# A change to a kernel

A Trainium2 kernel in raw Bass. Each change is traced through the code before it is run; then its result is given, and at the end why.

## The inputs

From the reference program:

~~~python
D_MODEL = 1024
BATCH = 1
SEQ = 256
DEPTH = 1
BRANCH_W = D_MODEL // 2
POOL_WINDOWS = (2, 4, 8, 16)
N_POOL_GROUPS = len(POOL_WINDOWS)
POOL_GROUP_W = BRANCH_W // N_POOL_GROUPS
DILATED_GROUPS = ((128, 1), (512, 4), (2048, 16))
N_ATT_GROUPS = len(DILATED_GROUPS)
HEAD_DIM = 64
HEADS_PER_GROUP = BRANCH_W // HEAD_DIM
N_ATT_HEADS = N_ATT_GROUPS * HEADS_PER_GROUP
QKV_W = N_ATT_HEADS * HEAD_DIM
Q_BLOCK = 128
NUM_BUCKETS = 32
MAX_DISTANCE = 1024
IN_W = 2 * BRANCH_W + 3 * QKV_W + BRANCH_W + 2 * D_MODEL
RMS_EPS = 1e-6
NEG_INF = -1e30
DEPTH_2 = 2
N_MIXERS = 2
N_CONV_LAYERS = (DEPTH_2 + N_MIXERS - 1) // N_MIXERS
N_ATTN_LAYERS = DEPTH_2 // N_MIXERS
CONV_WIDTH = 3
N_HEADS = 16
N_KV_HEADS = 4
HEAD_DIM_2 = D_MODEL // N_HEADS
GROUP = N_HEADS // N_KV_HEADS
WINDOW = 128
BLOCK = 128
NEG_INF_2 = -1e30
N_BUCKETS = 32
MAX_DISTANCE_2 = 128
PEER_HEADS = 8
N_KEYS = 128
N_EXPERTS = N_KEYS * N_KEYS
PEER_TOPK = 16
QUERY_DIM = 256
SUB_DIM = QUERY_DIM // 2
def setup_inputs(seed=0):
    out = dict(first_inputs(seed))
    for name, value in second_inputs(seed + 1).items():
        if name != "x":
            out[name + "_2"] = value
    return out
def setup_inputs(seed=0):
    import zlib
    import numpy as np
    out = dict(_drawn_inputs(seed))
    spreads = {}
    factors = {'b_gate': 8.0,
     'attn_norm_g_2': 8.0,
     'attn_sink_2': 8.0,
     'rel_bias_2': 8.0,
     'ffn_norm_g_2': 8.0,
     'peer_w_q_2': 3.716,
     'peer_subkeys_2': 3.732,
     'peer_u_2': 4.127,
     'peer_v_2': 3.7,
     'final_norm_g_2': 2.873}
    for name, (base, spread) in spreads.items():
        noise = np.random.default_rng([zlib.crc32(name.encode()), seed]).standard_normal(out[name].shape)
        drawn = base * np.exp(spread * noise) if base else spread * noise
        out[name] = __import__('jax').numpy.asarray(drawn.astype(out[name].dtype))
    for name, factor in factors.items():
        out[name] = (out[name] * factor).astype(out[name].dtype)
    return out
~~~

## The kernel

This version passes the check below. Parts that the changes do not touch are left out, as marked.

~~~python
from contextlib import ExitStack
import numpy as np
import concourse.bass as bass
from concourse import mybir
F32 = mybir.dt.float32
U32 = mybir.dt.uint32
ALU = mybir.AluOpType
ACT = mybir.ActivationFunctionType
AX_X = mybir.AxisListType.X
P = 128
SEQ = 256
D = 1024
TILES = SEQ // P
KC = D // P
EPS = 1e-6
MASKED = -1e30
ONE = 1
LOWEST = -3e38
BRANCH = 512
A_IN, A_GATE, Q1, K1, V1, B_GATE, G_LOG = 0, 512, 1024, 2560, 4096, 5632, 6144
GROUPS = ((128, 1), (512, 4), (2048, 16))
NG = len(GROUPS)
HEADS1 = 8
HD = 64
POOL_GROUPS = 4
REL = 512
HANKEL = 384
HEADS2 = 16
WINDOW2 = 128
PEER_HEADS = 8
NKEYS = 128
TOPK = 16
EXPERTS = NKEYS * NKEYS
UNITS = PEER_HEADS * TILES
HALF = TOPK // 2
PF_NORM, PF_CONV, PF_ATT, PF_POOL, PF_BG, PF_CW = 0, 8, 16, 24, 28, 44
PF_ALL = 68
C_ID, C_REV, C_INV, C_IOTA = 0, 128, 256, 1280
C_ALL = 1296
FILLS = ([3] * 4 + [1] * 14, [3] * 4 + [1] * 9, [3] * 4 + [1] + [2] * 2 + [1] * 6)
QUERY_FILLS = (((2, 9), (0, 11)), ((2, 12), (0, 15)))
def landed_value(b, use):
    return 16 * sum(FILLS[b][:use + 1])
def buckets(rel, far):
    n = np.abs(rel)
    nf = np.maximum(n, 1).astype(np.float32)
    large = 8 + (np.log(nf / np.float32(8)) / np.float32(np.log(far / 8)) * np.float32(8)).astype(np.int32)
    return np.where(rel > 0, 16, 0) + np.where(n < 8, n, np.minimum(large, 15))
def bucket_table():
    rel = np.arange(REL) - (SEQ - 1)
    inside = np.abs(rel) < SEQ
    rows = []
    for window, dil in GROUPS:
        rows.append(np.where(inside & (rel % dil == 0) & (np.abs(rel) <= window // 2), buckets(rel, 1024), 32))
    rows.append(np.where(inside & (np.abs(rel) <= WINDOW2), buckets(rel, 128), 32))
    return (np.arange(33)[:, None] == np.concatenate(rows)[None, :]).astype(np.float32)
def constants():
    c = np.zeros((P, C_ALL), np.float32)
    c[:, C_ID:C_ID + P] = np.eye(P)
    c[:, C_REV:C_REV + P] = np.eye(P)[::-1]
    pos = np.arange(SEQ)
    for g in range(POOL_GROUPS):
        half = 1 << g
        count = np.minimum(pos + half - 1, SEQ - 1) - np.maximum(pos - half, 0) + 1
        c[:, C_INV + g * SEQ:C_INV + (g + 1) * SEQ] = np.float32(1) / count.astype(np.float32)
    c[:, C_IOTA:C_IOTA + TOPK] = np.arange(TOPK)
    return c
def build(nc, A, out):
    with ExitStack() as ctx:
        def sb(name, shape, dt=F32):
            return ctx.enter_context(nc.sbuf_tensor(name, shape, dt))
        def sem(name):
            return ctx.enter_context(nc.semaphore(name))
        bias_rows1 = nc.dram_tensor("bias_rows1", [HEADS1, NG, REL], F32)
        bias_rows2 = nc.dram_tensor("bias_rows2", [HEADS2, REL], F32)
        ps = [ctx.enter_context(nc.psum_tensor(f"ps{i}", [P, 1024], F32)) for i in range(4)]
        psA, psB, psC, psD = ps
        wbuf = sb("wbuf", [P, 3, KC, 512])
        x = sb("x", [P, TILES, D])
        xn = sb("xn", [P, TILES, D])
        hT = sb("hT", [P, KC, SEQ])
        gain_row = sb("gain_row", [P, D])
        pf = sb("pf", [P, PF_ALL])
        const = sb("const", [P, C_ALL])
        rb = sb("rb", [P, 24 + HEADS2])
        sinks = sb("sinks", [P, HEADS2])
# ... lines 87 to 90 left out
        small = sb("small", [P, 64])
        arena = sb("arena", [P, 30720])
        ident = const[:, C_ID:C_ID + P]
        reverse = const[:, C_REV:C_REV + P]
        inv_count = const[:, C_INV:C_INV + 4 * SEQ].rearrange("p (g t) -> p g t", g=4)
        iota16 = const[:, C_IOTA:C_IOTA + TOPK]
        def at(first, *shape):
            n = int(np.prod(shape))
            v = arena[:, first:first + n]
            if len(shape) == 2:
                v = v.rearrange("p (a b) -> p a b", a=shape[0])
            elif len(shape) == 3:
                v = v.rearrange("p (a b c) -> p a b c", a=shape[0], b=shape[1])
            return v
        hank1 = at(0, 24, HANKEL)
        qz = at(9216, 2, NG, SEQ)
        kT = at(10752, NG, SEQ)
        v1 = at(11520, TILES, NG * P)
# ... lines 109 to 111 left out
        bucket = at(16384, 4 * REL)
        row1 = at(18432, NG, REL)
        row2 = at(19968, REL)
        PAD = 8
        uT = at(16384, 4, SEQ + 2 * PAD)
        win2 = at(17472, 4, SEQ + 2 * PAD)
        win4 = at(18560, 4, SEQ + 2 * PAD)
# ... lines 119 to 136 left out
        pqT = at(16384, 4, SEQ)
        scores = at(17408, TILES, 4, NKEYS)
# ... lines 139 to 153 left out
        coef = at(24112, 2, TOPK)
        SUBK = 28672
        subk = at(SUBK, 16, NKEYS)
        hank2 = at(0, HEADS2, HANKEL)
        qz2 = at(6144, 8, SEQ)
        kT2 = at(8192, 2 * SEQ)
        v2 = at(8704, TILES, 256)
# ... lines 161 to 163 left out
        zeros = at(28544, P)
# ... lines 165 to 171 left out
        zeros_ready = sem("zeros_ready")
        rows_done = sem("rows_done")
        rows_copied = sem("rows_copied")
        rows_stored = sem("rows_stored")
        hank1_loaded = sem("hank1_loaded")
        hank2_loaded = sem("hank2_loaded")
        gain_loaded = sem("gain_loaded")
        subk_loaded = sem("subk_loaded")
        wpool_loaded = sem("wpool_loaded")
        w_landed = [sem(f"w_landed{b}") for b in range(3)]
        chunk_done = [sem(f"chunk_done{b}") for b in range(3)]
# ... lines 183 to 196 left out
        exp1_done = sem("exp1_done")
# ... lines 198 to 216 left out
        sc2_done = sem("sc2_done")
# ... lines 218 to 223 left out
        pq_copied = sem("pq_copied")
        keys_done = sem("keys_done")
        scores_ready = sem("scores_ready")
        topk_done = sem("topk_done")
        gate_exp = sem("gate_exp")
        expert_ready = sem("expert_ready")
        u_landed = [sem(f"u_landed{e}") for e in range(HALF)]
# ... lines 231 to 243 left out
        def cols(w, first, n):
            return w.rearrange("(k p) c -> p k c", p=P)[:, :, first:first + n]
# ... lines 246 to 259 left out
            def load(b, use, src):
                sp.wait_ge(chunk_done[b], ONE + use)
                sp.dma_start(wbuf[:, b], src).then_inc(w_landed[b], 16)
# ... lines 263 to 282 left out
            def load_queries(layer):
                (b, use), (b1, use1) = QUERY_FILLS[layer]
                load(b, use, cols(A["peer_w_q_2"][layer], 0, 512))
                for c in range(3):
                    load(b1, use1 + c, cols(A["peer_w_q_2"][layer], (c + 1) * 512, 512))
# ... lines 288 to 307 left out
        def _(pool):
            for s in counts_from_one:
                pool.sem_inc(s, ONE)
            nc.gpsimd.memset(rb[:], MASKED).then_inc(rb_cleared, 1)
            pool.wait_ge(rb_cleared, 1)
            pool.dma_start(rb[0:32, 0:24], A["rel_bias"]).then_inc(rb_loaded, 16)
            pool.dma_start(rb[0:32, 24:40], A["rel_bias_2"]).then_inc(rb_loaded, 16)
            pool.dma_start(sinks[:], A["attn_sink_2"][0].partition_broadcast(P)).then_inc(sinks_loaded, 16)
            nc.gpsimd.memset(qz[:], 0.0).then_inc(pads_zero, 1)
            pool.wait_ge(rows_copied, 2)
            pool.dma_start(bias_rows1.ap(), row1[0:HEADS1]).then_inc(rows_stored, 16)
            pool.dma_start(bias_rows2.ap(), row2[0:HEADS2]).then_inc(rows_stored, 16)
            pool.wait_ge(rows_stored, 32)
            pool.dma_start(hank1, bass.AP(bias_rows1, 0, [[1, P], [REL, HEADS1 * NG], [1, HANKEL]])).then_inc(hank1_loaded, 16)
            nc.gpsimd.memset(uT[:], 0.0).then_inc(pads_zero, 1)
            pool.wait_ge(att1_done, ONE + 16)
            pool.dma_start(wpool, A["w_pool"][0].rearrange("g c d -> c g d")).then_inc(wpool_loaded, 16)
            nc.gpsimd.memset(cu[:], 0.0).then_inc(pads_zero, 1)
            def gathers(layer):
                def half(unit, t, b):
                    n = unit * 2 + b
                    pool.wait_ge(dots_done, ONE + n)
                    pool.sem_inc(pool_waited, 1)
                    for e in range(HALF):
                        idx = expert[:, t, b * HALF + e:b * HALF + e + 1]
                        pool.indirect_dma_start(uring[:, e], None, A["peer_u_2"],
                                                bass.IndirectOffsetOnAxis(ap=idx, axis=0)).then_inc(u_landed[e], 16)
                    pool.wait_ge(v_used, ONE + n)
                    pool.sem_inc(pool_waited, 1)
                    for e in range(HALF):
                        idx = expert[:, t, b * HALF + e:b * HALF + e + 1]
                        pool.indirect_dma_start(vring[:, e], None, A["peer_v_2"],
                                                bass.IndirectOffsetOnAxis(ap=idx, axis=0)).then_inc(v_landed[e], 16)
                with pool.Fori(0, PEER_HEADS) as h:
                    for t in range(TILES):
                        unit = h * TILES + (UNITS * layer + t)
                        pool.wait_ge(expert_ready, unit + 1)
                        for b in range(2):
                            half(unit, t, b)
            gathers(0)
            pool.wait_ge(x_added, 6)
            pool.dma_start(hank2, bass.AP(bias_rows2, 0, [[1, P], [REL, HEADS2], [1, HANKEL]])).then_inc(hank2_loaded, 16)
            nc.gpsimd.memset(qz2[:], 0.0).then_inc(pads_zero, 1)
            gathers(1)
        @block.scalar
        def _(act):
            def norm(k, junk_free=None):
                for t in range(TILES):
                    nc.scalar.activation(xn[:, t], x[:, t], ACT.Square, accum_out=sumsq[:, t:t + 1]).then_inc(sumsq_done, 1)
                act.wait_ge(meansq_done, k + 1)
                nc.scalar.activation(root[:], meansq[:], ACT.Sqrt).then_inc(root_done, 1)
            def turned_out(n, gain):
                for bank in (0, 2):
                    act.wait_ge(turned, 4 * n + bank + 1)
                    for c in (2 * bank, 2 * bank + 1):
                        src = ps[bank // 2][:, (c % 4) * SEQ:(c % 4 + 1) * SEQ]
                        if gain is None:
                            last = nc.scalar.activation(hT[:, c], src, ACT.Copy)
                        else:
                            last = nc.scalar.activation(hT[:, c], src, ACT.Copy, scale=pf[:, gain + c:gain + c + 1])
                    last.then_inc(turned_act, 1)
# ... lines 369 to 385 left out
                def exp(u):
                    act.wait_ge(max1_done, i * 4 + u + 1)
                    act.wait_ge(probT1_done, ONE + i * 4 + max(u - 1, 0))
                    nc.scalar.activation(prob1[:, u % 2], ps[2 + u % 2][:, 0:768], ACT.Exp, bias=small[:, u:u + 1],
                                         accum_out=small[:, 4 + u:5 + u]).then_inc(exp1_done, 1)
# ... lines 391 to 420 left out
            def peer(layer):
# ... lines 422 to 424 left out
                def queries_out(chunk, b, use):
                    act.wait_ge(chunk_done[b], use + (ONE + 1))
                    act.wait_ge(keys_done, chunk + ONE)
                    nc.scalar.activation(pqT[:], psC[:].rearrange("p (m t) -> p m t", m=4), ACT.Copy).then_inc(pq_copied, 1)
                def scores_out(chunk):
                    act.wait_ge(keys_done, chunk + (ONE + 1))
                    act.wait_ge(topk_done, chunk * 4 + ONE)
                    nc.scalar.activation(scores[:].rearrange("p t s n -> p (t s n)"), psD[:], ACT.Copy).then_inc(scores_ready, 1)
                def softmax_exp(unit, t):
                    act.wait_ge(topk_done, unit + (ONE + 1))
                    nc.scalar.activation(gate_e, sel_v, ACT.Exp, bias=small[:, 8:9], accum_out=small[:, 9:10]).then_inc(gate_exp, 1)
                def mix(unit, t, b):
                    n = unit * 2 + b
                    e0 = b * HALF
                    act.wait_ge(dots_done, ONE + n + 1)
                    nc.scalar.activation(act_e[:, t, e0:e0 + HALF], dot[:, t, e0:e0 + HALF], ACT.Gelu).then_inc(gelu_done, 1)
                    act.wait_ge(coef_done, n + 1)
                    act.wait_ge(v_used, ONE + unit * 2)
                    for e in range(HALF):
                        nc.scalar.activation(diag[:, b, e], ident, ACT.Copy, scale=coef[:, t, e0 + e:e0 + e + 1])\
                            .then_inc(diag_done, 1)
                base = UNITS * layer
                first, (b1, use1) = QUERY_FILLS[layer]
                def chunk(c, last):
                    for k in range(4):
                        unit = c * 4 + (base + k)
                        if k == 3 and not last:
                            scores_out(c + (4 * layer + 1))
                        mix(unit, k % 2, 0)
                        if k < 3 or not last:
                            softmax_exp(unit + 1, 1 - k % 2)
                        mix(unit, k % 2, 1)
                        if k == 2 and not last:
                            queries_out(c + (4 * layer + 1), b1, c + use1)
                queries_out(4 * layer, *first)
                scores_out(4 * layer)
                softmax_exp(base, 0)
                with act.Fori(0, 3) as c:
                    chunk(c, False)
# ... lines 464 to 468 left out
            turned_out(3, PF_ATT)
            act.wait_ge(chunk_done[1], ONE + 12)
            nc.scalar.activation(kT2, psC[:, 0:512], ACT.Copy).then_inc(kv2_copied, 1)
            act.wait_ge(pads_zero, 4)
            with act.Fori(0, 2) as c:
                act.wait_ge(chunk_done[2], ONE + c + 11)
                act.wait_ge(sc2_done, ONE + c * 16)
                for i in range(8):
# ... lines 477 to 491 left out
        def _(pe):
            mm = nc.tensor.matmul
            def turn(n, src):
                for bank in range(4):
                    for c in (2 * bank, 2 * bank + 1):
                        for t in range(TILES):
                            last = nc.tensor.transpose(ps[bank // 2][:, (c % 4) * SEQ + t * P:(c % 4) * SEQ + (t + 1) * P],
                                                       src[:, t, c * P:(c + 1) * P], ident)
                    last.then_inc(turned, 1)
            def turned_in(n):
                pe.wait_ge(turned_act, 2 * n + 2)
                pe.wait_ge(turned_dve, 2 * n + 2)
            def columns(dst, b, use, src=hT, k0=0, k1=KC, count=True):
                pe.wait_ge(w_landed[b], landed_value(b, use))
                for m in range(4):
                    for k in range(k0, k1):
                        last = mm(dst[:, m * SEQ:(m + 1) * SEQ], wbuf[:, b, k, m * P:(m + 1) * P], src[:, k - k0],
                                  start=(k == k0), stop=(k == k1 - 1))
                if count:
                    last.then_inc(chunk_done[b], 1)
            def rows(dst, b, use, src):
                pe.wait_ge(w_landed[b], landed_value(b, use))
                for t in range(TILES):
                    for k in range(KC):
                        last = mm(dst[:, t * 512:(t + 1) * 512], src[:, k, t * P:(t + 1) * P], wbuf[:, b, k],
                                  start=(k == 0), stop=(k == KC - 1))
                last.then_inc(chunk_done[b], 1)
            pe.wait_ge(const_loaded, 32)
            pe.wait_ge(rb_loaded, 32)
# ... lines 521 to 526 left out
            turn(0, xn)
            turned_in(0)
            pe.wait_ge(rows_copied, 2)
            pe.wait_ge(hank1_loaded, 16)
            with pe.Fori(0, HEADS1 // 2) as i:
                def project(dst, b):
                    pe.wait_ge(w_landed[b], i * 48 + 48)
                    for g in range(NG):
                        for k in range(KC):
                            last = mm(dst[:, g * SEQ:(g + 1) * SEQ], wbuf[:, b, k, g * P:(g + 1) * P], hT[:, k],
                                      start=(k == 0), stop=(k == KC - 1))
                    last.then_inc(chunk_done[b], 1)
                def score(u):
                    a, t, dst = u // 2, u % 2, ps[2 + u % 2]
                    pe.wait_ge(exp1_done, ONE + i * 4 + max(u - 1, 0))
                    for g in range(NG):
                        mm(dst[:, g * SEQ:(g + 1) * SEQ], qz[:, a, g, t * P:(t + 1) * P], kT[:, g], start=True, stop=False)
                        last = mm(dst[:, g * SEQ:(g + 1) * SEQ], reverse,
                                  arena[:, bass.ds(i * (6 * HANKEL) + ((a * NG + g) * HANKEL + P * (1 - t)), SEQ)],
                                  start=False, stop=True)
                    last.then_inc(sc1_done, 1)
                def turn_probs(u):
                    pe.wait_ge(exp1_done, ONE + i * 4 + u + 1)
                    pe.wait_ge(probT1_copied, ONE + i * 4 + u)
                    for m in range(6):
                        last = nc.tensor.transpose(psB[:, m * P:(m + 1) * P], prob1[:, u % 2, m * P:(m + 1) * P], ident)
                    last.then_inc(probT1_done, 1)
                def times_v(u):
                    a = u // 2
                    pe.wait_ge(probT1_copied, ONE + i * 4 + u + 1)
                    pe.wait_ge(att1_done, ONE + i * 4 + max(u - 1, 0))
                    for m in range(6):
                        g, kt = m // 2, m % 2
                        last = mm(psA[:, (u % 2) * 512:(u % 2) * 512 + HD], probT1[:, u % 2, m],
                                  v1[:, kt, g * P + a * HD:g * P + a * HD + HD], start=(m == 0), stop=(m == 5))
                    last.then_inc(av1_done, 1)
# ... lines 563 to 633 left out
            def peer(layer):
# ... lines 635 to 637 left out
                turn(2 + 3 * layer, xn)
                turned_in(2 + 3 * layer)
                (b0, use0), (b1, use1) = QUERY_FILLS[layer]
                columns(psC, b0, use0)
                def keys(chunk):
                    pe.wait_ge(pq_copied, chunk + 1)
                    pe.wait_ge(scores_ready, chunk) if not isinstance(chunk, int) or chunk else None
                    for t in range(TILES):
                        for m in range(4):
                            last = mm(psD[:, t * 512 + m * NKEYS:t * 512 + (m + 1) * NKEYS], pqT[:, m, t * P:(t + 1) * P],
                                      next_keys(chunk, m), start=True, stop=True)
                    last.then_inc(keys_done, 1)
                def next_keys(chunk, m):
                    c = chunk - 4 * layer
                    return subk[:, m] if isinstance(c, int) else arena[:, bass.ds(c * (4 * NKEYS) + (SUBK + m * NKEYS), NKEYS)]
                pe.wait_ge(subk_loaded, 16 * (layer + 1))
                keys(4 * layer)
                pe.wait_ge(zeros_ready, 1)
                for t in range(TILES):
                    for s in range(2):
                        mm(ps[t][:, s * 512:(s + 1) * 512], zeros, xn[:, 0, 0:512], start=True, stop=False,
                           skip_group_check=True)
                def chunk(c, last):
                    for k in range(4):
                        for b in range(2):
                            n = c * 8 + (2 * UNITS * layer + 2 * k + b)
                            m = 2 * k + b - 2
                            if not last and 0 <= m < 4:
                                if m == 0:
                                    pe.wait_ge(w_landed[b1], c * 16 + landed_value(b1, use1))
                                    pe.wait_ge(pq_copied, c + (4 * layer + 1))
                                for kc in range(KC):
                                    mq = mm(psC[:, m * SEQ:(m + 1) * SEQ], wbuf[:, b1, kc, m * P:(m + 1) * P], hT[:, kc],
                                            start=(kc == 0), stop=(kc == KC - 1))
                                if m == 3:
                                    mq.then_inc(chunk_done[b1], 1)
                            if not last and k == 3 and b == 0:
                                keys(c + (4 * layer + 1))
                            for e in range(HALF):
                                pe.wait_ge(v_landed[e], n * 16 + 16)
                                pe.wait_ge(diag_done, n * HALF + (e + 1))
                                for s in range(2):
                                    mv = mm(ps[k % 2][:, s * 512:(s + 1) * 512], diag[:, b, e], vring[:, e, s * 512:(s + 1) * 512],
                                            start=False, stop=False, skip_group_check=True)
                            mv.then_inc(v_used, 1)
# ... lines 683 to 689 left out
            turned_in(3)
            pe.wait_ge(w_landed[1], landed_value(1, 11))
            for m in range(2):
                for k in range(KC):
                    mm(psC[:, m * SEQ:(m + 1) * SEQ], wbuf[:, 1, k, m * P:(m + 1) * P], hT[:, k], start=(k == 0), stop=(k == KC - 1))
            for t in range(TILES):
                for k in range(KC):
                    last = mm(psC[:, 512 + t * 256:512 + (t + 1) * 256], hT[:, k, t * P:(t + 1) * P], wbuf[:, 1, k, 256:512],
                              start=(k == 0), stop=(k == KC - 1))
            last.then_inc(chunk_done[1], 1)
            pe.wait_ge(kv2_copied, 1)
            pe.wait_ge(v2_copied, 1)
            pe.wait_ge(hank2_loaded, 16)
            pe.wait_ge(sinks_loaded, 16)
            with pe.Fori(0, 2) as c:
                pe.wait_ge(w_landed[2], c * 16 + landed_value(2, 10))
                pe.wait_ge(att2_done, ONE + c * 16)
                for m in range(4):
                    for k in range(KC):
                        last = mm(psA[:, m * SEQ:(m + 1) * SEQ], wbuf[:, 2, k, m * P:(m + 1) * P], hT[:, k],
                                  start=(k == 0), stop=(k == KC - 1))
                last.then_inc(chunk_done[2], 1)
                pe.wait_ge(q2_copied, c + 1)
                def score(u):
                    i, t = u // 2, u % 2
                    dst = ps[2 + u // 2 % 2][:, (u % 2) * 512:(u % 2) * 512 + 257]
                    pe.wait_ge(exp2_done, ONE + c * 16 + max(u - 3, 0))
                    mm(dst[:, 256:257], reverse, sinks[:, bass.ds(c * 8 + i, 1)], start=True, stop=True)
                    mm(dst[:, 0:256], qz2[:, i, t * P:(t + 1) * P], kT2[:, bass.ds(c * SEQ, SEQ)], start=True, stop=False)
                    mm(dst[:, 0:256], reverse, arena[:, bass.ds(c * (8 * HANKEL) + (i * HANKEL + P * (1 - t)), SEQ)],
                       start=False, stop=True).then_inc(sc2_done, 1)
                def turn_probs(u):
                    pe.wait_ge(exp2_done, ONE + c * 16 + u + 1)
                    pe.wait_ge(probT2_copied, ONE + c * 16 + max(u - 1, 0))
                    for kt in range(2):
                        last = nc.tensor.transpose(psB[:, (u % 2) * 512 + kt * P:(u % 2) * 512 + (kt + 1) * P],
                                                   prob2[:, u % 4, kt * P:(kt + 1) * P], ident)
                    last.then_inc(probT2_done, 1)
                def times_v(u):
                    i = u // 2
                    pe.wait_ge(probT2_copied, ONE + c * 16 + u + 1)
                    pe.wait_ge(att2_done, ONE + c * 16 + max(u - 1, 0))
                    for kt in range(2):
                        last = mm(psA[:, (u % 2) * 512:(u % 2) * 512 + HD], probT2[:, u % 4, kt],
                                  v2[:, kt, bass.ds(c * P + (i // 4) * HD, HD)], start=(kt == 0), stop=(kt == 1))
                    last.then_inc(av2_done, 1)
# ... lines 736 to 749 left out
        def _(dve):
            class Chain:
                first, n = 0, 0
                def link(self, ins):
                    self.n += 1
                    ins.then_inc(dve_step, 1)
                    dve.wait_ge(dve_step, self.first + self.n)
                def loop(self, i, per):
                    self.before, self.first, self.n, self.per = self.first + self.n, i * per + (self.first + self.n), 0, per
                def end(self, times):
                    assert self.n == self.per, self.n
                    self.first, self.n = self.before + times * self.per, 0
            chain = Chain()
            link = chain.link
            def norm(k):
                dve.wait_ge(sumsq_done, 2 * k + 2)
                nc.vector.tensor_scalar(meansq[:], sumsq[:], 1.0 / D, EPS, ALU.mult, ALU.add).then_inc(meansq_done, 1)
                dve.wait_ge(meansq_done, k + 1)
                dve.wait_ge(root_done, k + 1)
                link(nc.vector.reciprocal(root[:], root[:]))
                link(nc.vector.tensor_tensor(rinv[:], root[:], root[:], ALU.mult))
                link(nc.vector.tensor_tensor(rinv[:], rinv[:], meansq[:], ALU.mult))
                link(nc.vector.tensor_scalar(rinv[:], rinv[:], -0.5, 1.5, ALU.mult, ALU.add))
                link(nc.vector.tensor_tensor(rinv[:], rinv[:], root[:], ALU.mult))
            def plain(k):
                norm(k)
                for t in range(TILES):
                    nc.vector.tensor_scalar(xn[:, t], x[:, t], rinv[:, t:t + 1], None, ALU.mult).then_inc(xn_done, 1)
            def with_gain(k, gains, dst):
                norm(k)
                dve.wait_ge(gain_loaded, 16 * gains)
                for t in range(TILES):
                    nc.vector.scalar_tensor_tensor(out=dst[:, t], in0=x[:, t], scalar=rinv[:, t:t + 1], in1=gain_row[:],
                                                   op0=ALU.mult, op1=ALU.mult).then_inc(xn_done, 1)
            def turned_out(n, gain):
                for bank in (1, 3):
                    dve.wait_ge(turned, 4 * n + bank + 1)
                    for c in (2 * bank, 2 * bank + 1):
                        src = ps[bank // 2][:, (c % 4) * SEQ:(c % 4 + 1) * SEQ]
                        if gain is None:
                            last = nc.vector.tensor_copy(hT[:, c], src)
                        else:
                            last = nc.vector.tensor_scalar(hT[:, c], src, pf[:, gain + c:gain + c + 1], None, ALU.mult)
                    last.then_inc(turned_dve, 1)
            def residual(added, waits):
                for j, (s, value) in enumerate(waits):
                    dve.wait_ge(s, value)
                    dst = x[:, :, j * 512:(j + 1) * 512]
                    nc.vector.tensor_tensor(dst, ps[j][:].rearrange("p (t c) -> p t c", t=TILES), dst, ALU.add).then_inc(x_added, 1)
            nc.vector.memset(zeros, 0.0).then_inc(zeros_ready, 1)
            plain(0)
            dve.wait_ge(param_loaded, 16)
            turned_out(0, PF_NORM)
            with dve.Fori(0, HEADS1 // 2) as i:
                chain.loop(i, 4)
                dve.wait_ge(chunk_done[1], ONE + i + 1)
                dve.wait_ge(sc1_done, ONE + i * 4)
                nc.vector.tensor_copy(kT[:], psB[:, 0:768].rearrange("p (g t) -> p g t", g=NG)).then_inc(k1_copied, 1)
                def row_max(u):
                    dve.wait_ge(sc1_done, ONE + i * 4 + u + 1)
                    dve.wait_ge(exp1_done, ONE + i * 4 + max(u - 1, 0))
                    nc.vector.tensor_reduce(small[:, u:u + 1], ps[2 + u % 2][:, 0:768], AX_X, ALU.max, negate=True)\
                        .then_inc(max1_done, 1)
                def copy_probs(u):
                    dve.wait_ge(probT1_done, ONE + i * 4 + u + 1)
                    dve.wait_ge(av1_done, ONE + i * 4 + max(u - 1, 0))
                    nc.vector.tensor_copy(probT1[:, u % 2], psB[:, 0:768].rearrange("p (m t) -> p m t", m=6))\
                        .then_inc(probT1_copied, 1)
                def output(u):
                    a, t = u // 2, u % 2
                    link(nc.vector.reciprocal(small[:, 10 + u:11 + u], small[:, 4 + u:5 + u]))
                    dve.wait_ge(av1_done, ONE + i * 4 + u + 1)
                    nc.vector.tensor_scalar(att1[:, t, bass.ds(i * P + a * HD, HD)], psA[:, (u % 2) * 512:(u % 2) * 512 + HD],
                                            small[:, 10 + u:11 + u], None, ALU.mult).then_inc(att1_done, 1)
                row_max(0)
                row_max(1)
# ... lines 826 to 833 left out
                output(2)
                output(3)
            chain.end(HEADS1 // 2)
            dve.wait_ge(pads_zero, 2)
            dve.wait_ge(chunk_done[0], ONE + 5)
            link(nc.vector.tensor_copy(uT[:, :, PAD:PAD + SEQ], psA[:].rearrange("p (g t) -> p g t", g=4)))
            def window(dst, src, g, lo, hi, shift):
                left = 1 if shift == 0 else shift
                link(nc.vector.tensor_tensor(dst[:, g:4, PAD + lo:PAD + hi], src[:, g:4, PAD + lo - left:PAD + hi - left],
                                             src[:, g:4, PAD + lo + shift:PAD + hi + shift], ALU.add))
# ... lines 844 to 899 left out
            def peer(layer):
# ... lines 901 to 903 left out
                def apart():
                    dve.sem_inc(dve_waited, 1)
                def linked(ins):
                    link(ins)
                    apart()
# ... lines 909 to 924 left out
                def topk(unit, t, head, chunk=None):
                    if chunk is not None:
                        dve.wait_ge(scores_ready, chunk + 1)
                        apart()
                    top16(lambda p, r: top_v[:, p, 8 * r:8 * r + 8], lambda p, r: top_i[:, p, 8 * r:8 * r + 8],
                          lambda p: scores[:, t, 2 * head + p], 2)
                    grid = cand.rearrange("p (a b) -> p a b", a=TOPK)
                    linked(nc.vector.tensor_tensor(grid, top_v[:, 0].unsqueeze(2).to_broadcast([P, TOPK, TOPK]),
                                                 top_v[:, 1].unsqueeze(1).to_broadcast([P, TOPK, TOPK]), ALU.add))
                    top16(lambda p, r: sel_v[:, 8 * r:8 * r + 8], lambda p, r: sel_p[:, 8 * r:8 * r + 8], lambda p: cand, 1)
                    nc.vector.tensor_scalar(small[:, 8:9], sel_v[:, 0:1], -1.0, None, ALU.mult).then_inc(topk_done, 1)
                    nc.vector.tensor_scalar(sel_i, sel_p, 4, None, ALU.logical_shift_right)
                    link(nc.vector.tensor_scalar(sel_j, sel_p, 15, None, ALU.bitwise_and))
                    for p, sel in enumerate((sel_i, sel_j)):
                        last = nc.vector.tensor_tensor(onehot[:, p], sel.unsqueeze(2).to_broadcast([P, TOPK, TOPK]),
                                                       iota16.unsqueeze(1).to_broadcast([P, TOPK, TOPK]), ALU.is_equal)
                    link(last)
                    for p in range(2):
                        last = nc.vector.tensor_tensor(onehot[:, p], onehot[:, p],
                                                       top_i[:, p].unsqueeze(1).to_broadcast([P, TOPK, TOPK]), ALU.mult)
                    link(last)
                    link(nc.vector.tensor_reduce(key_ij[:], onehot[:], AX_X, ALU.add))
                    link(nc.vector.tensor_scalar(key_ij[:, 0], key_ij[:, 0], float(NKEYS), float(EXPERTS * layer), ALU.mult, ALU.add))
                    dve.wait_ge(v_used, ONE + 2 * unit - 2 if not isinstance(unit, int) else max(2 * unit - 2, 0))
                    nc.vector.tensor_tensor(expert[:, t], key_ij[:, 0], key_ij[:, 1], ALU.add).then_inc(expert_ready, 1)
                    dve.wait_ge(gate_exp, unit + 1)
                    link(nc.vector.reciprocal(small[:, 14:15], small[:, 9:10]))
                    link(nc.vector.tensor_scalar(gate[:, t], gate_e, small[:, 14:15], None, ALU.mult))
                STEPS = 18
                def dots(unit, t, b):
                    n = unit * 2 + b
                    for e in range(HALF):
                        dve.wait_ge(u_landed[e], n * 16 + 16)
                        last = nc.vector.tensor_tensor_reduce(out=uring[:, e], in0=xn[:, t], in1=uring[:, e], scale=1.0,
                                                              scalar=0.0, op0=ALU.mult, op1=ALU.add,
                                                              accum_out=dot[:, t, b * HALF + e:b * HALF + e + 1])
                    last.then_inc(dots_done, 1)
                def coefs(unit, t, b):
                    n = unit * 2 + b
                    dve.wait_ge(gelu_done, n + 1)
                    e = slice(b * HALF, (b + 1) * HALF)
                    nc.vector.tensor_tensor(coef[:, t, e], act_e[:, t, e], gate[:, t, e], ALU.mult).then_inc(coef_done, 1)
                base = UNITS * layer
                def chunk(c, last):
                    for k in range(4):
                        unit = c * 4 + (base + k)
                        dots(unit, k % 2, 0)
                        coefs(unit, k % 2, 0)
                        if k < 3:
                            topk(unit + 1, (k + 1) % 2, (k + 1) // 2)
                        elif not last:
                            topk(unit + 1, 0, 0, c + (4 * layer + 1))
                        dots(unit, k % 2, 1)
                        coefs(unit, k % 2, 1)
                topk(base, 0, 0, 4 * layer)
                with dve.Fori(0, 3) as c:
                    chain.loop(c, 4 * STEPS)
                    chunk(c, False)
                chain.end(3)
                chunk(3, True)
                for t in range(TILES):
                    dve.wait_ge(v_used, ONE + 2 * UNITS * (layer + 1))
                    nc.vector.tensor_tensor(x[:, t], ps[t][:], x[:, t], ALU.add).then_inc(x_added, 1)
            peer(0)
            dve.wait_ge(x_added, 6)
            plain(4)
            turned_out(3, PF_ATT)
            dve.wait_ge(chunk_done[1], ONE + 12)
            nc.vector.tensor_copy(v2[:], psC[:, 512:1024].rearrange("p (t c) -> p t c", t=TILES)).then_inc(v2_copied, 1)
            with dve.Fori(0, 2) as c:
                chain.loop(c, 16)
                def row_max(u):
                    dve.wait_ge(sc2_done, ONE + c * 16 + u + 1)
                    nc.vector.tensor_reduce(small[:, 16 + u:17 + u], ps[2 + u // 2 % 2][:, (u % 2) * 512:(u % 2) * 512 + 257],
                                            AX_X, ALU.max, negate=True).then_inc(max2_done, 1)
                def copy_probs(u):
                    dve.wait_ge(probT2_done, ONE + c * 16 + u + 1)
                    dve.wait_ge(av2_done, ONE + c * 16 + max(u - 3, 0))
                    nc.vector.tensor_copy(probT2[:, u % 4], psB[:, (u % 2) * 512:(u % 2) * 512 + 256].rearrange(
                        "p (m t) -> p m t", m=2)).then_inc(probT2_copied, 1)
                def output(u):
                    i, t = u // 2, u % 2
                    link(nc.vector.reciprocal(small[:, 48 + u % 2:49 + u % 2], small[:, 32 + u:33 + u]))
                    dve.wait_ge(av2_done, ONE + c * 16 + u + 1)
                    nc.vector.tensor_scalar(att2[:, t, bass.ds(c * 512 + i * HD, HD)], psA[:, (u % 2) * 512:(u % 2) * 512 + HD],
                                            small[:, 48 + u % 2:49 + u % 2], None, ALU.mult).then_inc(att2_done, 1)
                for s in range(16 + 3):
                    if s < 16:
# ... lines 1013 to 1023 left out
def kernel(**inputs):
    import concourse.bacc as bacc
    from concourse.bass_utils import run_bass_kernel_spmd
    def raw(name):
        return np.ascontiguousarray(inputs[name])
    def feature_columns(v):
        return np.ascontiguousarray(np.reshape(v, (-1, P)).T)
# ... lines 1031 to 1041 left out
    aps = {n: nc.dram_tensor(f"in_{n}", a.shape, mybir.dt.from_np(a.dtype), kind="ExternalInput").ap()
           for n, a in arrays.items()}
    out = nc.dram_tensor("out", (SEQ, D), F32, kind="ExternalOutput").ap()
# ... lines 1045 to 1048 left out
~~~

## The check

Each version is built for the chip and then run in the instruction-level simulator with its race detector on. The run must end, and the outputs must be finite and agree with the reference within bounds. A version can fail by a data race, a semaphore race, a deadlock, NaN or inf, wrong values, a read of memory that it has not written, or a refusal by the build. The simulator fills memory that was never written with NaN and refuses most reads of bytes that still belong to an earlier tile.

## Change 1, to the kernel above

~~~diff
--- before.py
+++ after.py
@@ -35,8 +35,8 @@
 HALF = TOPK // 2
 PF_NORM, PF_CONV, PF_ATT, PF_POOL, PF_BG, PF_CW = 0, 8, 16, 24, 28, 44
 PF_ALL = 68
-C_ID, C_REV, C_INV, C_IOTA = 0, 128, 256, 1280
-C_ALL = 1296
+C_ID, C_INV, C_IOTA = 0, 128, 1152
+C_ALL = 1168
 FILLS = ([3] * 4 + [1] * 14, [3] * 4 + [1] * 9, [3] * 4 + [1] + [2] * 2 + [1] * 6)
 QUERY_FILLS = (((2, 9), (0, 11)), ((2, 12), (0, 15)))
 def landed_value(b, use):
@@ -47,7 +47,7 @@
     large = 8 + (np.log(nf / np.float32(8)) / np.float32(np.log(far / 8)) * np.float32(8)).astype(np.int32)
     return np.where(rel > 0, 16, 0) + np.where(n < 8, n, np.minimum(large, 15))
 def bucket_table():
-    rel = np.arange(REL) - (SEQ - 1)
+    rel = (SEQ - 1) - np.arange(REL)
     inside = np.abs(rel) < SEQ
     rows = []
     for window, dil in GROUPS:
@@ -57,7 +57,6 @@
 def constants():
     c = np.zeros((P, C_ALL), np.float32)
     c[:, C_ID:C_ID + P] = np.eye(P)
-    c[:, C_REV:C_REV + P] = np.eye(P)[::-1]
     pos = np.arange(SEQ)
     for g in range(POOL_GROUPS):
         half = 1 << g
@@ -91,7 +90,6 @@
         small = sb("small", [P, 64])
         arena = sb("arena", [P, 30720])
         ident = const[:, C_ID:C_ID + P]
-        reverse = const[:, C_REV:C_REV + P]
         inv_count = const[:, C_INV:C_INV + 4 * SEQ].rearrange("p (g t) -> p g t", g=4)
         iota16 = const[:, C_IOTA:C_IOTA + TOPK]
         def at(first, *shape):
@@ -102,7 +100,7 @@
             elif len(shape) == 3:
                 v = v.rearrange("p (a b c) -> p a b c", a=shape[0], b=shape[1])
             return v
-        hank1 = at(0, 24, HANKEL)
+        bias1 = at(0, 24, HANKEL)
         qz = at(9216, 2, NG, SEQ)
         kT = at(10752, NG, SEQ)
         v1 = at(11520, TILES, NG * P)
@@ -112,6 +110,7 @@
         bucket = at(16384, 4 * REL)
         row1 = at(18432, NG, REL)
         row2 = at(19968, REL)
+        hank1 = at(20480, 24, HANKEL)
         PAD = 8
         uT = at(16384, 4, SEQ + 2 * PAD)
         win2 = at(17472, 4, SEQ + 2 * PAD)
@@ -154,7 +153,8 @@
         coef = at(24112, 2, TOPK)
         SUBK = 28672
         subk = at(SUBK, 16, NKEYS)
-        hank2 = at(0, HEADS2, HANKEL)
+        bias2 = at(0, HEADS2, HANKEL)
+        hank2 = at(13344, HEADS2, HANKEL)
         qz2 = at(6144, 8, SEQ)
         kT2 = at(8192, 2 * SEQ)
         v2 = at(8704, TILES, 256)
@@ -173,6 +173,7 @@
         rows_done = sem("rows_done")
         rows_copied = sem("rows_copied")
         rows_stored = sem("rows_stored")
+        bias_ready = sem("bias_ready")
         hank1_loaded = sem("hank1_loaded")
         hank2_loaded = sem("hank2_loaded")
         gain_loaded = sem("gain_loaded")
@@ -224,6 +225,10 @@
         pq_copied = sem("pq_copied")
         keys_done = sem("keys_done")
         scores_ready = sem("scores_ready")
+        first_queries = sem("first_queries")
+        first_copied = sem("first_copied")
+        first_keys = sem("first_keys")
+        first_scores = sem("first_scores")
         topk_done = sem("topk_done")
         gate_exp = sem("gate_exp")
         expert_ready = sem("expert_ready")
@@ -319,6 +324,8 @@
             pool.dma_start(bias_rows2.ap(), row2[0:HEADS2]).then_inc(rows_stored, 16)
             pool.wait_ge(rows_stored, 32)
             pool.dma_start(hank1, bass.AP(bias_rows1, 0, [[1, P], [REL, HEADS1 * NG], [1, HANKEL]])).then_inc(hank1_loaded, 16)
+            pool.wait_ge(hank1_loaded, 16)
+            nc.gpsimd.tensor_copy(bias1[:, 12:24], hank1[:, 12:24, ::-1]).then_inc(bias_ready, 1)
             nc.gpsimd.memset(uT[:], 0.0).then_inc(pads_zero, 1)
             pool.wait_ge(att1_done, ONE + 16)
             pool.dma_start(wpool, A["w_pool"][0].rearrange("g c d -> c g d")).then_inc(wpool_loaded, 16)
@@ -348,10 +355,12 @@
             pool.wait_ge(x_added, 6)
             pool.dma_start(hank2, bass.AP(bias_rows2, 0, [[1, P], [REL, HEADS2], [1, HANKEL]])).then_inc(hank2_loaded, 16)
             nc.gpsimd.memset(qz2[:], 0.0).then_inc(pads_zero, 1)
+            pool.wait_ge(hank2_loaded, 16)
+            nc.gpsimd.tensor_copy(bias2, hank2[:, :, ::-1]).then_inc(bias_ready, 1)
             gathers(1)
         @block.scalar
         def _(act):
-            def norm(k, junk_free=None):
+            def norm(k):
                 for t in range(TILES):
                     nc.scalar.activation(xn[:, t], x[:, t], ACT.Square, accum_out=sumsq[:, t:t + 1]).then_inc(sumsq_done, 1)
                 act.wait_ge(meansq_done, k + 1)
@@ -456,8 +465,17 @@
                         mix(unit, k % 2, 1)
                         if k == 2 and not last:
                             queries_out(c + (4 * layer + 1), b1, c + use1)
-                queries_out(4 * layer, *first)
-                scores_out(4 * layer)
+                head_scores = psD[:].rearrange("p (t s n) -> p t s n", t=TILES, s=4)
+                act.wait_ge(first_queries, layer + 1)
+                act.wait_ge(keys_done, 4 * layer + ONE)
+                nc.scalar.activation(pqT[:, 0:2], psC[:, 0:512].rearrange("p (m t) -> p m t", m=2), ACT.Copy).then_inc(first_copied, 1)
+                act.wait_ge(first_keys, layer + 1)
+                act.wait_ge(topk_done, 16 * layer + ONE)
+                nc.scalar.activation(scores[:, :, 0:2], head_scores[:, :, 0:2], ACT.Copy).then_inc(first_scores, 1)
+                act.wait_ge(chunk_done[first[0]], first[1] + (ONE + 1))
+                nc.scalar.activation(pqT[:, 2:4], psC[:, 512:1024].rearrange("p (m t) -> p m t", m=2), ACT.Copy).then_inc(pq_copied, 1)
+                act.wait_ge(keys_done, 4 * layer + (ONE + 1))
+                nc.scalar.activation(scores[:, :, 2:4], head_scores[:, :, 2:4], ACT.Copy).then_inc(scores_ready, 1)
                 softmax_exp(base, 0)
                 with act.Fori(0, 3) as c:
                     chunk(c, False)
@@ -527,7 +545,6 @@
             turn(0, xn)
             turned_in(0)
             pe.wait_ge(rows_copied, 2)
-            pe.wait_ge(hank1_loaded, 16)
             with pe.Fori(0, HEADS1 // 2) as i:
                 def project(dst, b):
                     pe.wait_ge(w_landed[b], i * 48 + 48)
@@ -540,10 +557,7 @@
                     a, t, dst = u // 2, u % 2, ps[2 + u % 2]
                     pe.wait_ge(exp1_done, ONE + i * 4 + max(u - 1, 0))
                     for g in range(NG):
-                        mm(dst[:, g * SEQ:(g + 1) * SEQ], qz[:, a, g, t * P:(t + 1) * P], kT[:, g], start=True, stop=False)
-                        last = mm(dst[:, g * SEQ:(g + 1) * SEQ], reverse,
-                                  arena[:, bass.ds(i * (6 * HANKEL) + ((a * NG + g) * HANKEL + P * (1 - t)), SEQ)],
-                                  start=False, stop=True)
+                        last = mm(dst[:, g * SEQ:(g + 1) * SEQ], qz[:, a, g, t * P:(t + 1) * P], kT[:, g], start=True, stop=True)
                     last.then_inc(sc1_done, 1)
                 def turn_probs(u):
                     pe.wait_ge(exp1_done, ONE + i * 4 + u + 1)
@@ -638,20 +652,30 @@
                 turn(2 + 3 * layer, xn)
                 turned_in(2 + 3 * layer)
                 (b0, use0), (b1, use1) = QUERY_FILLS[layer]
-                columns(psC, b0, use0)
-                def keys(chunk):
-                    pe.wait_ge(pq_copied, chunk + 1)
-                    pe.wait_ge(scores_ready, chunk) if not isinstance(chunk, int) or chunk else None
+                def keys(chunk, heads=range(4)):
                     for t in range(TILES):
-                        for m in range(4):
+                        for m in heads:
                             last = mm(psD[:, t * 512 + m * NKEYS:t * 512 + (m + 1) * NKEYS], pqT[:, m, t * P:(t + 1) * P],
                                       next_keys(chunk, m), start=True, stop=True)
-                    last.then_inc(keys_done, 1)
+                    return last
                 def next_keys(chunk, m):
                     c = chunk - 4 * layer
                     return subk[:, m] if isinstance(c, int) else arena[:, bass.ds(c * (4 * NKEYS) + (SUBK + m * NKEYS), NKEYS)]
-                pe.wait_ge(subk_loaded, 16 * (layer + 1))
-                keys(4 * layer)
+                pe.wait_ge(w_landed[b0], landed_value(b0, use0))
+                for m in range(4):
+                    for k in range(KC):
+                        last = mm(psC[:, m * SEQ:(m + 1) * SEQ], wbuf[:, b0, k, m * P:(m + 1) * P], hT[:, k],
+                                  start=(k == 0), stop=(k == KC - 1))
+                    if m == 1:
+                        last.then_inc(first_queries, 1)
+                        pe.wait_ge(subk_loaded, 16 * (layer + 1))
+                        pe.wait_ge(first_copied, layer + 1)
+                        if layer:
+                            pe.wait_ge(scores_ready, 4 * layer)
+                        keys(4 * layer, (0, 1)).then_inc(first_keys, 1)
+                last.then_inc(chunk_done[b0], 1)
+                pe.wait_ge(pq_copied, 4 * layer + 1)
+                keys(4 * layer, (2, 3)).then_inc(keys_done, 1)
                 pe.wait_ge(zeros_ready, 1)
                 for t in range(TILES):
                     for s in range(2):
@@ -672,7 +696,9 @@
                                 if m == 3:
                                     mq.then_inc(chunk_done[b1], 1)
                             if not last and k == 3 and b == 0:
-                                keys(c + (4 * layer + 1))
+                                pe.wait_ge(pq_copied, c + (4 * layer + 2))
+                                pe.wait_ge(scores_ready, c + (4 * layer + 1))
+                                keys(c + (4 * layer + 1)).then_inc(keys_done, 1)
                             for e in range(HALF):
                                 pe.wait_ge(v_landed[e], n * 16 + 16)
                                 pe.wait_ge(diag_done, n * HALF + (e + 1))
@@ -699,7 +725,6 @@
             last.then_inc(chunk_done[1], 1)
             pe.wait_ge(kv2_copied, 1)
             pe.wait_ge(v2_copied, 1)
-            pe.wait_ge(hank2_loaded, 16)
             pe.wait_ge(sinks_loaded, 16)
             with pe.Fori(0, 2) as c:
                 pe.wait_ge(w_landed[2], c * 16 + landed_value(2, 10))
@@ -714,10 +739,8 @@
                     i, t = u // 2, u % 2
                     dst = ps[2 + u // 2 % 2][:, (u % 2) * 512:(u % 2) * 512 + 257]
                     pe.wait_ge(exp2_done, ONE + c * 16 + max(u - 3, 0))
-                    mm(dst[:, 256:257], reverse, sinks[:, bass.ds(c * 8 + i, 1)], start=True, stop=True)
-                    mm(dst[:, 0:256], qz2[:, i, t * P:(t + 1) * P], kT2[:, bass.ds(c * SEQ, SEQ)], start=True, stop=False)
-                    mm(dst[:, 0:256], reverse, arena[:, bass.ds(c * (8 * HANKEL) + (i * HANKEL + P * (1 - t)), SEQ)],
-                       start=False, stop=True).then_inc(sc2_done, 1)
+                    mm(dst[:, 256:257], ident, sinks[:, bass.ds(c * 8 + i, 1)], start=True, stop=True)
+                    mm(dst[:, 0:256], qz2[:, i, t * P:(t + 1) * P], kT2[:, bass.ds(c * SEQ, SEQ)], start=True, stop=True).then_inc(sc2_done, 1)
                 def turn_probs(u):
                     pe.wait_ge(exp2_done, ONE + c * 16 + u + 1)
                     pe.wait_ge(probT2_copied, ONE + c * 16 + max(u - 1, 0))
@@ -800,14 +823,22 @@
             plain(0)
             dve.wait_ge(param_loaded, 16)
             turned_out(0, PF_NORM)
+            def tile_of_bias(first, heads, t):
+                tables = arena[:, bass.ds(first, heads * HANKEL)].rearrange("p (h m) -> p h m", h=heads)
+                return tables[:, :, P * (1 - t):P * (1 - t) + SEQ]
+            dve.wait_ge(hank1_loaded, 16)
+            link(nc.vector.tensor_copy(bias1[:, 0:12], hank1[:, 0:12, ::-1]))
+            dve.wait_ge(bias_ready, 1)
             with dve.Fori(0, HEADS1 // 2) as i:
-                chain.loop(i, 4)
+                chain.loop(i, 8)
                 dve.wait_ge(chunk_done[1], ONE + i + 1)
                 dve.wait_ge(sc1_done, ONE + i * 4)
                 nc.vector.tensor_copy(kT[:], psB[:, 0:768].rearrange("p (g t) -> p g t", g=NG)).then_inc(k1_copied, 1)
                 def row_max(u):
                     dve.wait_ge(sc1_done, ONE + i * 4 + u + 1)
-                    dve.wait_ge(exp1_done, ONE + i * 4 + max(u - 1, 0))
+                    biased = ps[2 + u % 2][:, 0:768].rearrange("p (g t) -> p g t", g=NG)
+                    link(nc.vector.tensor_tensor(biased, biased, tile_of_bias(i * (6 * HANKEL) + u // 2 * NG * HANKEL, NG, u % 2),
+                                                 ALU.add))
                     nc.vector.tensor_reduce(small[:, u:u + 1], ps[2 + u % 2][:, 0:768], AX_X, ALU.max, negate=True)\
                         .then_inc(max1_done, 1)
                 def copy_probs(u):
@@ -976,7 +1007,11 @@
                             topk(unit + 1, 0, 0, c + (4 * layer + 1))
                         dots(unit, k % 2, 1)
                         coefs(unit, k % 2, 1)
-                topk(base, 0, 0, 4 * layer)
+                dve.wait_ge(first_scores, layer + 1)
+                apart()
+                topk(base, 0, 0)
+                dve.wait_ge(scores_ready, 4 * layer + 1)
+                apart()
                 with dve.Fori(0, 3) as c:
                     chain.loop(c, 4 * STEPS)
                     chunk(c, False)
@@ -991,10 +1026,13 @@
             turned_out(3, PF_ATT)
             dve.wait_ge(chunk_done[1], ONE + 12)
             nc.vector.tensor_copy(v2[:], psC[:, 512:1024].rearrange("p (t c) -> p t c", t=TILES)).then_inc(v2_copied, 1)
+            dve.wait_ge(bias_ready, 2)
             with dve.Fori(0, 2) as c:
-                chain.loop(c, 16)
+                chain.loop(c, 32)
                 def row_max(u):
                     dve.wait_ge(sc2_done, ONE + c * 16 + u + 1)
+                    biased = ps[2 + u // 2 % 2][:, (u % 2) * 512:(u % 2) * 512 + 256].rearrange("p (h t) -> p h t", h=1)
+                    link(nc.vector.tensor_tensor(biased, biased, tile_of_bias(c * (8 * HANKEL) + u // 2 * HANKEL, 1, u % 2), ALU.add))
                     nc.vector.tensor_reduce(small[:, 16 + u:17 + u], ps[2 + u // 2 % 2][:, (u % 2) * 512:(u % 2) * 512 + 257],
                                             AX_X, ALU.max, negate=True).then_inc(max2_done, 1)
                 def copy_probs(u):
~~~

### Trace

1. The diff, in order.
- Constants: `C_REV` and `reverse` go, `C_INV`=128, `C_IOTA`=1152, `C_ALL`=1168, and the `bucket_table` sign flips.
- Arena: `bias1` at 0, `hank1` at 20480, `bias2` at 0, `hank2` at 13344.
- Semaphores: `bias_ready`, `first_queries`, `first_copied`, `first_keys`, `first_scores`.
- Pool: waits `hank1_loaded` and copies tables 12:24 reversed; later copies all of `hank2` reversed.
- ACT: the first query chunk of each layer leaves psC and psD in halves.
- PE: the bias matmuls and the hank waits go, sinks use `ident`, and the first columns/keys are split with waits moved.
- DVE: reverses tables 0:12, adds bias in PSUM in both `row_max`, chains become 8 and 32, and the first `topk` is gated on `first_scores`.

2. Constant layout: 128 + 4*256 = 1152, then 16 gives 1168. The columns tile exactly.

3. Index arithmetic. Before, output row p read hank[127-p, 128(1-t)+k], so rel = k-(128t+p). Now bias[p, m] = hank[p, 383-m] = row[p+383-m]. With m = 128(1-t)+k the index is p+128t+255-k, and rel = 255-index = k-(128t+p). The two agree. Row index reaches at most 127+383 = 510, inside 512.

4. Sinks. `sinks` is broadcast to all partitions, so `ident` and the reversal give the same column 256.

5. `row_max` in attention 1 lost its `exp1_done` wait. Does it overwrite small[:, u] or psC/psD early? It waits `sc1_done` >= ONE+4i+u+1, and PE `score(u)` itself waited `exp1_done` >= ONE+4i+max(u-1,0). For u=0, i=1 that covers all four earlier exps; for u=3 it covers exp 0 and 1, and psD's last user was u=1. The old wait is implied. `link` orders add before reduce, and `max1_done` gates exp. Chain: 4 adds and 4 reciprocals = 8; attention 2 has 16+16 = 32. Each add has one PSUM and one SBUF tensor input and fp32 output, which the Trainium skill's PSUM page permits.

6. Attention 2: `score(u)` waits `exp2_done` of u-4 before reusing its bank, and DVE waits `sc2_done`. The add touches columns 0:256, the reduce 257 columns of one bank. `mm` into 256:257 is closed before the other group starts. Consistent.

7. Peer split, layer 0. PE fills m=0,1 (psC bank 0), `first_queries`=1; ACT copies, `first_copied`=1; `keys(0,(0,1))`, `first_keys`=1; PE goes on to m=2,3 in psC bank 1. ACT copies heads 0,1 from psD, then waits `chunk_done`, then raises `pq_copied`. PE's second keys group writes the same psD banks, but only after `pq_copied` >= 1, raised by a later activation in ACT's FIFO. No bank conflict and no cycle. Layer 1 waits `scores_ready` >= 4, matching four chunks of layer 0. In the loop c=0 waits `pq_copied` 2 and `scores_ready` 1; c=2 waits 4 and 3. These equal the old numbers.

8. DVE's first `topk` reads scores[:,0,0:2], raised by `first_scores`. The later wait `scores_ready` >= 1 precedes the chunk loop, which reads heads 2,3. `apart` counts stay paired with the added waits; no consumer of it is printed. Parts of kernel and peer are left out.

9. Arena span of the new `hank1`: 24*384 = 9216 words, 20480 up to 29696. Which printed buffers lie inside? `row2` ends at 20480, so it is clear. `zeros = at(28544, P)` covers 28544..28671: inside. `subk` starts at 28672: its first 1024 words are inside too. Before, `hank1` was at 0..9215 and touched neither.

10. Follow `zeros`. Its only printed write is `nc.vector.memset(zeros, 0.0).then_inc(zeros_ready, 1)`, DVE's first instruction. Pool then issues the `hank1` DMA after `rows_copied` 2 and `rows_stored` 32, over those same words. DVE waits `hank1_loaded` before its copies and never clears `zeros` again in the printed lines. PE's `pe.wait_ge(zeros_ready, 1)` in peer is satisfied by the early memset. So PE's weights there are table contents.

11. Which contents? 28544-20480 = 8064 = 21*384: table 21, head 7, group 0, positions 0..127. Element [p, m] is row[p+m], rel = 255-p-m. The first group keeps only |rel| <= 64, so every p+m < 191 holds bucket 32, which `rb` keeps at `MASKED` = -1e30. Each column m of the weights therefore has many -1e30 entries.

12. Effect. `mm(ps[t][...], zeros, xn[:, 0, 0:512], start=True, stop=False)` should put zeros in psA and psB. It puts about 1e30 times sums of normalised xn there. The `vring` matmuls accumulate with start=False. At the end `nc.vector.tensor_tensor(x[:, t], ps[t][:], x[:, t], ALU.add)` gives x near 1e30 or 1e31, still finite. The next `norm` runs `ACT.Square` with a row sum: about 1e60, beyond fp32, so inf. Reciprocal of inf is 0, and rinv multiplies 0 by inf: NaN.

13. Is there an earlier race? Memset against the DMA: DVE's memset precedes `meansq_done`, which ACT waits on in `norm`; whether ACT copies the rows after that norm is in left-out lines, so the order to Pool's DMA cannot be settled. The `subk` load is also left out: if SP issues it early it collides with `hank1` at 28672..29695, and if after attention it is ordered. Both are possible races.

14. `hank2` at 13344..19487 is loaded after `x_added` 6, when layer 0 has drained. `pool.wait_ge(hank2_loaded, 16)` closes the copy's read, and `bias_ready` 2 closes DVE's. The attention 2 scratch layout is not printed, so overlap there stays open. `bias1` is closed by `link` and `bias_ready` 1.

15. Weighing. The overwritten `zeros` is certain on every schedule that places the load after the memset, which is at DVE's start, and leads to inf and NaN in the norm after the first peer layer. A data race reported on `zeros` or `subk` would come earlier but depends on lines left out. The forecast is failure, with inf/NaN most likely and a data race the near alternative.

Verdict before the run: it produces NaN or inf (chance of passing: 4 in 100).

### Result

The version produced NaN or inf.

~~~text
NonfiniteError: dt.float32@x_set:[[2048, 128], [1, 1024]]_acted has 131072 nonfinite elements, 100%
~~~

## Trying a fix

Steps 9 to 12 found this fault. The message's 131072 elements are one 128 by 1024 tile of `x`, all nonfinite after `ACT.Square` in a `norm`. `hank1` must end by word 28544, where `zeros` starts; first word 19328 supplies that and also clears `subk`.

~~~diff
--- before.py
+++ after.py
@@ -111,5 +111,5 @@
         row1 = at(18432, NG, REL)
         row2 = at(19968, REL)
-        hank1 = at(20480, 24, HANKEL)
+        hank1 = at(19328, 24, HANKEL)
         PAD = 8
         uT = at(16384, 4, SEQ + 2 * PAD)
~~~

The load now fills words 19328 to 28543, so `zeros` and `subk` keep their contents. It newly covers, among others, parts of `row1` and all of `row2`, whose stores Pool awaits through `rows_stored` 32, and the end of `win4`, which DVE writes after both reversed copies. `uT` stays clear. The remaining risk is a left-out early use of words 19328 to 20479, or a second fault in later layers that the infinities hid. Chance of passing: 84 in 100.

The patched version passed the check.

The pass confirms that `zeros` survives once `hank1` ends at word 28543; the patched version was not run on a chip. It cures the fault and adds no wait. "`hank1` must end by word 28544" is too strong: clearing `zeros` after the copies' waits would also do. The claim that DVE writes `win4` after both copies rests on left-out `window` calls. The new overlap ties those words' reuse to the copies.

## Why change 1 failed

The rule is plain storage overlap, from the code: a constant cleared once must keep its words until its last read, and a semaphore raised by the early clear, here `zeros_ready`, says nothing of a later load over them. The kernel before the change kept `hank1` at 0 to 9215, clear of `zeros`. A chip would be harmed too: the same weights and fp32 overflow follow from the code (not run).

The trace in hindsight. Steps 9 to 12 decided it, and their address arithmetic holds. Step 9's list of printed buffers is incomplete: `coef = at(24112, 2, TOPK)` also lies inside `hank1`, before and after the patch. It is written in the peer layers, after DVE's waits on `hank1_loaded`, on its own reversed copy (`link`) and on `bias_ready`, so that overlap does no harm. The run stopped at the nonfinite activation output, so the reciprocal and 0 times inf of step 12 were not reached.

Step 13 rested on left-out lines for the rows copy and the `subk` load. The failing run went past the early memset, the `hank1` load and layer 0's `subk` load with no race reported. The patched version moves `hank1` off both buffers, so its pass says nothing about either pair. Step 14's open overlap for `hank2` is untouched by the patch, and the pass settles it for the simulator. The pass shows no second fault behind the first.

To carry over. When a buffer moves to a new arena range, list every view that overlaps that range, including constants cleared once at the start. For each, check that waits or explicit drains give one of two orders. Either its last use is over before the new buffer's load, as with `row1` and `row2` here, or any earlier use is over before that load and it is written afresh after the new buffer's last read and before its own next read. Otherwise keep the ranges apart.
